# A change to a kernel

A Trainium2 kernel in raw Bass. Each change is traced through the code before it is run; then its result is given, and at the end why.

## The inputs

From the reference program:

~~~python
D_MODEL = 1024
BATCH = 1
SEQ = 256
DEPTH = 2
GRID_W = 64
CTX_LEN = 256
N_MIXERS = 2
N_SUB = 3
D_FF = 2816
MACARON_W = 0.5
NORM_EPS = 1e-6
GDN_DK = 128
GDN_DV = 128
GDN_HEADS = D_MODEL // GDN_DV
GDN_CONV = 5
GDN_CHUNK = 64
GDN_IN = 4 * D_MODEL + 4 * GDN_HEADS
DIFF_HD = 64
DIFF_VD = 2 * DIFF_HD
DIFF_HEADS = D_MODEL // DIFF_VD
DIFF_IN = 3 * D_MODEL
Q_BLOCK = 128
ROPE_BASE = 10000.0
N_GDN = (DEPTH + 1) // 2
N_DIFF = DEPTH // 2
kernel_name = 'hybrid_gdn_diffattn_macaron_dit'
F32 = jnp.float32
_drawn_inputs = setup_inputs
def setup_inputs(seed: int = 0) -> dict:
    key = jax.random.key(seed)
    ks = jax.random.split(key, 24)
    nrm = jax.random.normal
    D = D_MODEL
    dt = jnp.exp(jax.random.uniform(ks[12], (N_GDN, 2, GDN_HEADS), F32, math.log(1e-3), math.log(1e-1)))
    return {
        'x': nrm(ks[0], (BATCH, SEQ, D), F32),
        'c': nrm(ks[1], (BATCH, D), F32),
        'ctx': nrm(ks[2], (BATCH, CTX_LEN, D), F32),
        'c_ctx': nrm(ks[3], (D,), F32),
        'w_mod': nrm(ks[4], (DEPTH, D, N_SUB * 3 * D), F32) * (0.5 * D ** -0.5),
        'b_mod': nrm(ks[5], (DEPTH, N_SUB * 3 * D), F32) * 0.02,
        'norm_pre': 1.0 + 0.02 * nrm(ks[6], (DEPTH, N_SUB, D), F32),
        'norm_post': 1.0 + 0.02 * nrm(ks[7], (DEPTH, N_SUB, D), F32),
        'ffn_w_in': nrm(ks[8], (DEPTH, 2, D, 2 * D_FF), F32) * D ** -0.5,
        'ffn_w_out': nrm(ks[9], (DEPTH, 2, D_FF, D), F32) * D_FF ** -0.5,
        'gdn_w_in': nrm(ks[10], (N_GDN, D, GDN_IN), F32) * D ** -0.5,
        'gdn_conv': nrm(ks[11], (N_GDN, GDN_CONV, 3 * D), F32) * GDN_CONV ** -0.5,
        'gdn_A_log': jnp.log(jax.random.uniform(ks[13], (N_GDN, 2, GDN_HEADS), F32, 1.0, 16.0)),
        'gdn_dt_bias': dt + jnp.log(-jnp.expm1(-dt)),
        'gdn_o_gain': 1.0 + 0.02 * nrm(ks[14], (N_GDN, GDN_DV), F32),
        'gdn_w_out': nrm(ks[15], (N_GDN, D, D), F32) * D ** -0.5,
        'diff_w_in': nrm(ks[16], (N_DIFF, D, DIFF_IN), F32) * D ** -0.5,
        'diff_lambda': nrm(ks[17], (N_DIFF, 4, DIFF_HD), F32) * 0.1,
        'diff_subln': 1.0 + 0.02 * nrm(ks[18], (N_DIFF, DIFF_VD), F32),
        'diff_w_out': nrm(ks[19], (N_DIFF, D, D), F32) * D ** -0.5,
    }
def setup_inputs(seed=0):
    import zlib
    import numpy as np
    out = dict(_drawn_inputs(seed))
    spreads = {}
    factors = {'norm_pre': 4.066,
     'norm_post': 5.508,
     'gdn_o_gain': 8.0,
     'diff_lambda': 5.719,
     'diff_subln': 8.0}
    for name, (base, spread) in spreads.items():
        noise = np.random.default_rng([zlib.crc32(name.encode()), seed]).standard_normal(out[name].shape)
        drawn = base * np.exp(spread * noise) if base else spread * noise
        out[name] = __import__('jax').numpy.asarray(drawn.astype(out[name].dtype))
    for name, factor in factors.items():
        out[name] = (out[name] * factor).astype(out[name].dtype)
    return out
~~~

## The kernel

This version passes the check below. Parts that the changes do not touch are left out, as marked.

~~~python
import math
from contextlib import ExitStack, contextmanager
import numpy as np
import concourse.bass as bass
from concourse import mybir
F32 = mybir.dt.float32
ALU = mybir.AluOpType
ACT = mybir.ActivationFunctionType
AX_X = mybir.AxisListType.X
ds = bass.ds
P = 128
D = 1024
KC = D // P
LAT = 256
CTX = 256
TOK = CTX + LAT
DFF = 2816
FC = DFF // P
# ... lines 19 to 38 left out
SUBS = [("ffn", 0, 0), ("gdn", 0, 1), ("ffn", 0, 2), ("ffn", 1, 0), ("diff", 1, 1), ("ffn", 1, 2)]
# ... lines 40 to 44 left out
N_SUMS = 7
MOD_FIRST = 2
MOD_EARLY = [2, 3]
MOD_PE = 4
MOD_LOOP = {0: 4, 2: 9, 3: 14}
MOD_LATE = {0: 8, 2: 13}
STEPS = [((0,), (1, 2)), ((3,), (4,)), ((5,), (6, 7)), ((), ())]
LATE_STEPS = {1: ((0,), (1, 2)), 2: ((3,), (4, 5)), 4: ((6,), (7,))}
SIDES = 2 * KC // 2
# ... lines 54 to 59 stand in the diff
def pre_event(n, v):
    return 2 * n + (1 - v) if n < 5 else 10
def halves_before(n):
    return SPLIT.index(n) * SIDES + (PAIRS - IN_FAST if n else 0)
def sums_before(n):
    return SPLIT.index(n) * 8 + (4 if n else 0)
INTO = (2, 3, 5)
POST_ONES = [post_event(n - 1, 0) for n in INTO]
PRE_ONES = [pre_event(n, 0) for n in INTO]
# ... lines 69 to 105 left out
    at, places = 0, {}
# ... lines 107 to 127 left out
SEMAPHORES = """
 consts_landed rows_landed ctx_landed x_landed lam_landed unit_started mod_taken
 rows_turned params_ready x_turned x_updated cond_ready banks_set pads_zeroed
 m_rows_copied m_turned m_ready m_scaled m_summed
 acc_done acc_freed scales_ready
# ... lines 133 to 141 left out
 ab_turned b_sigmoid a_abs a_exp g_ready G_summed G_exp head_closed
# ... lines 143 to 153 left out
def hybrid_backbone(nc, x, c, ctx_in, c_ctx, w_mod, b_mod, norm_pre, norm_post, ffn_w_in, ffn_w_out,
# ... lines 155 to 165 left out
    with ExitStack() as ctx:
        def sb(name, shape):
            return ctx.enter_context(nc.sbuf_tensor(name, shape, F32))
        S = {name: ctx.enter_context(nc.semaphore(name)) for name in SEMAPHORES}
        w_landed = [ctx.enter_context(nc.semaphore(f"w_landed{i}")) for i in range(SLOTS)]
        m_landed = [ctx.enter_context(nc.semaphore(f"m_landed{i}")) for i in range(MSLOTS)]
        bank = ctx.enter_context(nc.psum_tensor("bank", [P, 8, 512], F32))
        cst = sb("cst", [P, n_const])
        xs = sb("xs", [P, KC, TOK])
        hs = sb("hs", [P, KC, TOK])
        big = sb("big", [P, 4 * KC, TOK])
# ... lines 177 to 183 left out
        post_scale = sb("post_scale", [P, len(SUBS), 2, KC])
# ... lines 185 to 208 left out
        flat_big = big[:, :, :].rearrange("p a b -> p (a b)")
        flat_hs = hs[:, :, :].rearrange("p a b -> p (a b)")
        carve = Carver(room, ROOM)
        sg = carve(2, TOK)
        sq = carve(2, TOK)
        ssq = carve(TOK)
# ... lines 215 to 341 left out
        side = [slice(CTX, TOK), slice(0, CTX)]
        block = ctx.enter_context(nc.Block())
        def slot(s, k, width):
            return ring[:, s % SLOTS, 0:k * width].rearrange("p (k n) -> p k n", k=k)
# ... lines 346 to 380 left out
        def _(sp):
# ... lines 382 to 404 left out
            def load(w, unit, s, k, width, at, rows=P):
                sp.wait_ge(S["unit_started"], unit + 1)
                sp.dma_start(slot(s, k, width), w[:, ds(at, width)].rearrange("(k p) n -> p k n", p=rows)
                             ).then_inc(w_landed[s % SLOTS], 16)
            for n, (kind, l, j) in enumerate(SUBS):
                u = unit0[n]
                if kind == "ffn":
# ... lines 412 to 418 left out
                    uo = u + FC
# ... lines 420 to 427 left out
                else:
                    w_in, w_out = (gdn_w_in[0], gdn_w_out[0]) if kind == "gdn" else (diff_w_in[0], diff_w_out[0])
                    parts = [0, D, 2 * D, 3 * D] if kind == "gdn" else [D, 0, 2 * D]
                    uo = u
# ... lines 432 to 447 left out
        def _(pool):
# ... lines 449 to 488 left out
            pool.wait_ge(S["head_closed"], 1)
            delta_round(0, None, None, None)
            rounds(delta_round)
            pool.wait_ge(S["head_closed"], HEADS + 1)
            mod_loads(9, 9, 1, 2)
            pool.wait_ge(S["head_closed"], HEADS + 2)
            for h in range(HEADS):
                of("attn_root", h, 1, 1)
                nc.gpsimd.tensor_tensor(big[:, h + 3 * KC, 0:LAT], oat[h % 2], rat[h % 2], ALU.mult).then_inc(S["head_closed"], 1)
        @block.tensor
        def _(pe):
# ... lines 500 to 526 left out
            def unit_wait(unit, s):
                s %= SLOTS
                pe.wait_ge(w_landed[s], (unit - s) * (16 // SLOTS) + 16)
            def group(g, r, w, rhs, cols=TOK, rows=P, starts=False, ready=None):
                pe.wait_ge(S["acc_freed"], g + 1)
                n_k = w.shape[1]
                for k in range(n_k):
# ... lines 534 to 536 left out
                    if k == 0 and starts:
                        last.then_inc(S["unit_started"], 1)
                last.then_inc(S["acc_done"], 1)
            def post_sum(e):
# ... lines 541 to 544 left out
                if e in POST_ONES:
                    mm(bank[:, 6, LAT:TOK], ones, ssq[:, at:at + LAT], start=True, stop=True).then_inc(S["post_sum"], 1)
# ... lines 547 to 610 left out
            for n, (kind, l, j) in enumerate(SUBS):
                u0, g0 = unit0[n], group0[n]
# ... lines 613 to 615 left out
                def first_four():
                    e = post_event(n - 1, 0)
                    p = pre_event(n, 0)
                    def half(q, cols, v):
                        g = g0 + q
                        w = slot(u0 + q // 2, KC, 256)[:, :, (q % 2) * P:(q % 2 + 1) * P]
                        for k in range(KC):
                            if q == 0:
                                pe.wait_ge(S["h_ready"], pre_event(n, v) * KC + k + 1)
                            last = mm(bank[:, g % 4, cols], w[:, k, :], hs[:, k, cols], start=(k == 0), stop=(k == KC - 1),
                                      skip_group_check=True)
                            if k == 0 and (v, q) in ((1, 0), (0, 2)):
                                last.then_inc(S["unit_started"], 1)
# ... lines 629 to 633 left out
                    for q in range(4):
                        if q % 2 == 0:
                            unit_wait(u0 + q // 2, u0 + q // 2)
                        pe.wait_ge(S["acc_freed"], g0 + q + 1)
# ... lines 638 to 641 left out
                    for q in range(4):
                        half(q, side[0], 0).then_inc(S["acc_done"], 1)
                if n in SPLIT:
# ... lines 645 to 664 left out
                    def ahead_p1(j, between=None):
                        if j % 2 == 0:
                            unit_wait(u0 + j, u0 + j)
                        pe.wait_ge(S["acc_freed"], g0 + j + 1)
# ... lines 669 to 682 left out
                    def pair(j, c, short=False, sum_of=None, turn_of=None):
# ... lines 684 to 692 left out
                        else:
                            if jj == 0:
                                unit_wait(u0 + j, u0 + c)
# ... lines 696 to 723 left out
                    def last_two(j, c, freed):
# ... lines 725 to 730 left out
                        product(z, t4w[c // 2], jj, a22, False, first="unit_started" if freed else None).then_inc(S["prod4_done"], 1)
# ... lines 732 to 751 left out
                    uo, go, made_o = u0 + FC, g0, halves_before(n)
                    def out_product(p, b, w, rhs, start, done, frees=False):
                        for k in range(FH):
                            last = mm(bank[:, (go + b) % 4, 0:P], w[:, k, :], rhs[:, k, :], start=start and k == 0,
                                      stop=(k == FH - 1), skip_group_check=True)
                            if k == 0 and frees:
                                last.then_inc(S["unit_started"], 1)
                            if k == 1 and p == SIDES - 1 and done == "out4_done":
                                last.then_inc(S["acc_done"], 2 * KC)
# ... lines 761 to 805 left out
                if n == 5:
                    uo, go = u0 + FC, g0
                    def out_group(at, q, v, cols):
                        g = go + q
                        unit = uo + q
                        unit_wait(unit, unit)
                        pe.wait_ge(S["acc_freed"], g + 1)
                        w = slot(unit, FC, P)
                        for k in range(FC):
# ... lines 815 to 821 left out
                            if k == 0:
                                last.then_inc(S["unit_started"], 1)
                        last.then_inc(S["acc_done"], 1)
                if kind != "ffn":
                    first_four()
                if kind == "gdn":
                    def in_group(unit, jj, g):
                        if jj == 0:
                            unit_wait(unit, unit)
# ... lines 831 to 839 left out
                    def in_product(c, b, w, rhs, start, done, frees=False):
                        for k in range(KC // 2):
                            last = mm(bank[:, (g0 + b) % 4, 0:LAT], w[:, k, :], rhs[:, k, :], start=start and k == 0,
                                      stop=(k == KC // 2 - 1), skip_group_check=True)
                            if k == 0 and frees:
                                last.then_inc(S["unit_started"], 1)
                            if k == 1 and c == PAIRS - 1 and done == "out4_done":
                                last.then_inc(S["acc_done"], 2 * (PAIRS - IN_FAST) + 1)
# ... lines 848 to 856 left out
                    def in_pair(c):
                        i, x = c - IN_FAST, c % 2
                        b11, b21, t3, b22 = in_weights(c)
                        unit_wait(in_unit(c), in_unit(c))
                        if i < 2:
                            pe.wait_ge(S["acc_freed"], g0 + 5 + i)
# ... lines 863 to 868 left out
                        else:
                            pe.wait_ge(S["acc_freed"], g0 + 7)
# ... lines 871 to 878 left out
                        else:
                            pe.wait_ge(S["acc_freed"], g0 + 8)
# ... lines 881 to 883 left out
                    uz, gz = u0 + 13, g0 + 25
                    def early_gate(i):
                        if i % 2 == 0:
                            unit_wait(uz + i // 2, uz + i // 2)
                        w = slot(uz + i // 2, KC, 256)[:, :, (i % 2) * P:(i % 2 + 1) * P]
                        for k in range(KC):
                            last = mm(bank[:, GATE_BANK[i], :], w[:, k, :], hs[:, k, :], start=(k == 0), stop=(k == KC - 1))
                            if k == 0 and i == 2:
                                last.then_inc(S["unit_started"], 1)
                        last.then_inc(S["acc_done"], 1)
# ... lines 894 to 904 left out
                    for c in range(IN_FAST, PAIRS):
                        in_pair(c)
                        if c == IN_FAST:
                            unit_wait(ua, ua)
                            pe.wait_ge(S["m_ready"], 9)
                            w_ab = slot(ua, KC, 4 * HEADS)
                            for k in range(KC):
                                last = mm(bank[0:4 * HEADS, 5, :], w_ab[:, k, :], hs[:, k, :], start=(k == 0), stop=(k == KC - 1))
# ... lines 913 to 933 left out
                    def late_gate(i, half):
                        unit, g = uz + i // 2, gz + i
                        if half == 0:
                            if i % 2 == 0:
                                unit_wait(unit, unit)
                            pe.wait_ge(S["acc_freed"], g + (2 if i < 6 else 3))
                        w = slot(unit, KC, 256)[:, :, (i % 2) * P:(i % 2 + 1) * P]
                        for k in range(4 * half, 4 * half + 4):
                            last = mm(bank[:, 2 + i % 2, :], w[:, k, :], hs[:, k, :], start=(k == 0), stop=(k == KC - 1),
                                      skip_group_check=True)
                            if k == 0 and i % 2 == 0:
                                last.then_inc(S["unit_started"], 1)
                        if half:
                            last.then_inc(S["acc_done"], 1)
                    def gram_pair(n):
                        of("bounded", n, 2, 2)
                        for t in range(NC):
                            last = mm(bank[:, 6 + t // 2, (t % 2) * 256:(t % 2) * 256 + 256].rearrange("p (a b) -> p a b", a=2),
                                      big[:, n + KC, ch[t]], big[:, n:n + KC + 1:KC, ch[t]], start=True, stop=True)
                        last.then_inc(S["grams"], 1)
                    def spread_blocks(n):
                        of("rows_spread", n, 2, 2)
                        if n > 2:
                            of("head_closed", n - 3, 1, 2)
# ... lines 958 to 1012 left out
                    def turn_k(g, n):
# ... lines 1014 to 1017 left out
                        for t in range(NC):
                            last = turn(bank[:, 7, ch[t]], big[:, g + KC, ch[t]], ident)
                        last.then_inc(S["k_turned"], 1)
                    def turn_v(g, n):
# ... lines 1022 to 1025 left out
                        for t in range(NC):
                            last = turn(bank[:, 6, ch[t]], big[:, g + 2 * KC, ch[t]], ident)
                        last.then_inc(S["v_turned"], 1)
                    def state_keys(h, st):
                        for d in range(2):
                            of("s_updated", h, 6, 2 * (st - 1) + d + 1)
                            mm(bank[:, 2 + d, 0:P], big[:, h + KC, ch[WALK[d][st]]], state[:, d, :], start=True, stop=True
                               ).then_inc(S["ks_done"], 1)
                    def new_values(h, st):
                        for d in range(2):
# ... lines 1036 to 1038 left out
                            elif d == 0:
                                if h == 0:
                                    pe.wait_ge(S["acc_freed"], gz + KC - 1 + 5)
                                of("v_scaled", h, 1, 1)
                                of("y_updated", h, 2 * n_lev, 2 * n_lev)
                            mm(bank[:, 2 + d, P:2 * P], yy[h % 2][:, d, ch[t]],
                               r0[:, d, :] if st else big[:, h + 2 * KC, ch[t]], start=True, stop=True).then_inc(S["w_done"], 1)
# ... lines 1046 to 1057 left out
                            if st < NC - 1:
                                mm(bank[:, 2 + d, 2 * P:3 * P], ktok[h % 2][:, ch[t]], vs[:, d, :], start=True, stop=True
                                   ).then_inc(S["s_done"], 1)
                            last = mm(o[:, ch[t]], decay[h % 3][:, d, ch[t]], vo[:, d, :], start=(st == 0 and d == 0),
                                      stop=(st == NC - 1 and d == 1))
                        if st == NC - 1:
                            last.then_inc(S["o_done"], 1)
                    def turn_out(f):
                        of("o_scaled", f, 1, 1)
# ... lines 1067 to 1075 stand in the diff
                            elif h is not None:
                                new_values(h, 0)
                            if g is not None:
                                level_p1(g, q)
                            if g == 0 and q:
                                late_gate(4 + q, 0)
                            if n is not None and q == 3:
# ... lines 1083 to 1088 stand in the diff
                                late_gate(4 + q, 1)
                            if n is not None and q == 0:
                                gram_pair(n)
                            if f is not None and q == 2:
                                turn_out(f)
                            if g is not None and q == 3:
                                turn_v(g, n)
                                turn_k(g, n)
                            if h is not None:
# ... lines 1098 to 1104 left out
                    pe.wait_ge(S["y21_added"], SIDES + PAIRS - IN_FAST)
                    early_gate(2)
                    pe.wait_ge(S["y12_copied"], SIDES + PAIRS - IN_FAST)
                    early_gate(3)
                    spread_blocks(0)
                    late_gate(4, 0)
                    late_gate(4, 1)
                    pe.wait_ge(S["head_closed"], 1)
# ... lines 1113 to 1122 stand in the diff
                if kind == "diff":
                    def turn_back(i):
                        pe.wait_ge(S["acc_freed"], g0 + i + 1 + 4)
                        if i > 1:
                            pe.wait_ge(S["rotated"], i - 1)
                        x = big[:, KC + i, CTX:TOK] if i < KC else big[:, i - KC, 0:LAT]
                        mm(bank[:, 4 + i % 2, 0:LAT], k_("rot"), x, start=True, stop=True).then_inc(S["turned_back"], 1)
                    for i in range(2):
                        turn_back(i)
                    for part in range(2):
                        for r in range(4):
                            if part == 0 and r < 2:
                                continue
                            ux = u0 + part * 4 + r
                            unit_wait(ux, ux)
                            for jj in range(2):
                                g = g0 + part * 8 + 2 * r + jj
                                rhs = (lambda k: hs[:, k, CTX:TOK]) if part == 1 else (lambda k: hs[:, k, :])
                                group(g, g, slot(ux, KC, 256)[:, :, jj * P:(jj + 1) * P], rhs,
                                      cols=LAT if part == 1 else TOK, starts=(jj == 0))
                                turn_back(part * 8 + 2 * r + jj - 2)
                    for r in range(4):
                        ux = u0 + 8 + r
                        unit_wait(ux, ux)
                        for t in range(NC):
                            g = g0 + 16 + 4 * r + t
                            pe.wait_ge(S["acc_freed"], g + 1)
                            for k in range(KC):
                                last = mm(bank[:, g % 4, 0:256], hs[:, k, t * P:(t + 1) * P], slot(ux, KC, 256)[:, k, :],
                                          start=(k == 0), stop=(k == KC - 1))
                                if k == 0 and t == 0:
                                    last.then_inc(S["unit_started"], 1)
                            last.then_inc(S["acc_done"], 1)
# ... lines 1156 to 1159 left out
                    def scores(n, ts):
                        for t in ts:
                            for m in range(2):
# ... lines 1163 to 1165 left out
                                mm(bank[:, 4 + 2 * t + m, :], big[rows, n, t * P:(t + 1) * P], big[rows, n + KC, :],
# ... lines 1167 to 1188 left out
                    pe.wait_ge(S["head_closed"], HEADS + 2)
                    pe.wait_ge(S["acc_freed"], g0 + 32 + 4)
# ... lines 1191 to 1200 left out
                    pe.wait_ge(S["head_closed"], 2 * HEADS + 2)
                    uo, go = u0 + 12, g0 + 32
                    def out_group(at, q, v, cols):
                        r = q // 2
                        unit_wait(uo + r, uo + r)
                        group(go + q, go + q, slot(uo + r, KC, 256)[:, :, (q % 2) * P:(q % 2 + 1) * P],
                              lambda k: big[:, 3 * KC + k, 0:LAT], cols=LAT, starts=(q % 2 == 0))
# ... lines 1208 to 1224 left out
                elif n < 4:
                    e, p = post_event(n, 1), pre_event(n + 1, 1)
                    chain = {0: lambda: post_sum(e), 1: lambda: post_spread(e), 4: lambda: pre_sum(p), 5: lambda: pre_spread(p)}
                    for q in range(KC):
                        out_group(0, q, 1, side[1])
                    for q in range(KC):
                        out_group(1, q, 0, side[0])
                        chain.get(q, nothing)()
                elif n == 4:
                    for q in range(KC):
                        out_group(0, q, 0, side[0])
# ... lines 1236 to 1238 left out
                else:
# ... lines 1240 to 1245 left out
                    for q in range(KC):
# ... lines 1247 to 1250 left out
                        if q:
                            pe.wait_ge(S["acc_freed"], go + q + 4)
                            turn_row(hs, 5, q - 1)
                    post_sum(post_event(n, 0))
                    pe.wait_ge(S["acc_freed"], go + KC + 4)
                    pe.wait_ge(S["xy_copied"], 2 * KC - 1)
                    turn_row(hs, 5, KC - 1)
        @block.scalar
        def _(act):
            fn = nc.scalar.activation
            steps = Steps(act, S["act_steps"])
            def inv_root(dst, src, eps, scale):
                steps.link(fn(dst, src, ACT.Ln, bias=eps, scale=scale))
                return fn(dst, dst, ACT.Exp, scale=-0.5)
# ... lines 1265 to 1267 left out
            def post_rooted(e):
# ... lines 1269 to 1272 left out
                fn(rt[:, 0:2], bank[:, 6, 0:2], ACT.Sqrt, bias=eps_col[:, 0:1], scale=1.0 / D).then_inc(S["post_rooted"], 1)
            def x_squares(p, v, js):
                for jx in js:
# ... lines 1276 to 1278 left out
                    fn(squares(p, jx), xs[:, 2 * jx:2 * jx + 2, side[v]], ACT.Square
                       ).then_inc(S["x_squared"], 1)
            def pre_rooted(p):
# ... lines 1282 to 1285 left out
                fn(rt[:, 4:6], bank[:, 7, 0:2], ACT.Sqrt, bias=eps_col[:, 0:1], scale=1.0 / D).then_inc(S["pre_rooted"], 1)
            def affine(n, v, ks, after=0):
# ... lines 1288 to 1290 left out
                for k in ks:
                    act.wait_ge(S["h_scaled"], p * 4 + k // 2 + 1)
                    fn(hs[:, k, side[v]], hs[:, k, side[v]], ACT.Identity, bias=modv[:, m, v, k:k + 1],
                       scale=pre_scale[:, n, v, k:k + 1]).then_inc(S["h_ready"], 1 + (after if k == ks[-1] else 0))
            def copy_p1(n, j):
                act.wait_ge(S["prod1_done"], SPLIT.index(n) * FC + j + 1)
                width = split_of(n)[0]
                fn(p1c[j][:, 0:width], bank[:, (group0[n] + j) % 4, 0:width], ACT.Copy).then_inc(S["p1_copied"], 1)
# ... lines 1299 to 1309 left out
            for n, (kind, l, j) in enumerate(SUBS):
                g0 = group0[n]
                if n in SPLIT:
# ... lines 1313 to 1317 left out
                    def copy_u4(j, c):
                        act.wait_ge(S["prod5_done"], before + j + 1)
                        fn(u4c[c % 2][:, 0:width], x_bank(c), ACT.Copy).then_inc(S["u4_copied"], 1)
# ... lines 1321 to 1323 left out
                    def pair(j, c, short=False):
                        if not short or c:
                            copy_u4(j - 1, c + 3)
                        if not short:
                            act.wait_ge(S["prod1_done"], before + j + 1)
                            fn(p1c[c][:, 0:width], x_bank(c), ACT.Copy).then_inc(S["p1_copied"], 1)
# ... lines 1330 to 1337 left out
                        fn(u2c[c % 2][:, 0:width], x_bank(c), ACT.Copy).then_inc(S["u2_copied"], 1)
# ... lines 1339 to 1353 left out
                    go = g0
                if kind == "gdn":
# ... lines 1356 to 1366 left out
                    def decays(n):
                        for d in range(2):
                            of("bounded", n, 2, d + 1)
                            fn(decay[n % 3][:, d, :], decay[n % 3][:, d, :], ACT.Exp, scale=-1.0).then_inc(S["decays_done"], 1)
                    def take_tile(u):
                        act.wait_ge(S["acc_done"], g0 + u + 1)
                        fn(conv_in[:, u, :, PAD:PAD + LAT], bank[:, (g0 + u) % 4, :].rearrange("p (s t) -> p s t", s=2),
                           ACT.Copy).then_inc(S["acc_freed"], 1)
                    def conv_silu(u):
                        act.wait_ge(S["conv_done"], u + 1)
                        fn(big[:, u, :], convs[:, u % 2, :], ACT.Silu).then_inc(S["qkv_ready"], 1)
                    def gates_after(c):
                        if c == KC - 2:
# ... lines 1380 to 1385 left out
                            steps.link(fn(gate_t[:, 1, :], gate_t[:, 1, :], ACT.Exp, scale=-1.0))
# ... lines 1387 to 1397 left out
                    def square(u):
# ... lines 1399 to 1401 left out
                        fn(qk_sq[u % 2], big[:, u, :], ACT.Square).then_inc(S["qk_squared"], 1)
                    def in_bank(c):
                        return bank[:, (g0 + c % 2) % 4, 0:LAT]
                    def copy_c12(c):
                        act.wait_ge(S["out3_done"], SIDES + c - IN_FAST + 1)
                        act.wait_ge(S["conv_done"], 2 * c - 2)
                        fn(conv_in[:, 2 * (c % 2) + 1, 0, PAD:PAD + LAT], in_bank(c), ACT.Copy).then_inc(S["y12_copied"], 1)
# ... lines 1409 to 1413 left out
                    for c in range(IN_FAST, PAIRS):
# ... lines 1415 to 1418 left out
                        fn(in_p1[c % 2], in_bank(c), ACT.Copy).then_inc(S["o1_copied"], 1)
                        if i == 1:
                            act.wait_ge(S["ab_done"], 1)
                            fn(ab[0:32, :], bank[0:32, 5, :], ACT.Copy).then_inc(S["ab_copied"], 1)
# ... lines 1423 to 1431 left out
                        fn(in_u2[c % 2], in_bank(c), ACT.Copy).then_inc(S["o2_copied"], 1)
# ... lines 1433 to 1436 left out
                        fn(in_u4[c % 2], in_bank(c), ACT.Copy).then_inc(S["o4_copied"], 1)
# ... lines 1438 to 1444 left out
                    fn(pack[:, F_ROOT, 0:HEADS * NC], k_sum, ACT.Exp, scale=0.5).then_inc(S["k_root"], 1)
# ... lines 1446 to 1449 left out
                    def gate_exp(i):
                        g = gz + i
                        act.wait_ge(S["acc_done"], g + 1)
                        if i > 1:
                            act.wait_ge(S["acc_freed"], g + 3)
                        steps.link(fn(gate_e[i % 2], bank[:, (2 + i % 2) if i > 3 else GATE_BANK[i], :], ACT.Exp, scale=-1.0))
                        steps.link(fn(gate_e[i % 2], gate_e[i % 2], ACT.Ln, bias=eps_col[:, 2:3]))
                        fn(gate_e[i % 2], gate_e[i % 2], ACT.Exp, scale=-1.0).then_inc(S["gate_exp"], 1)
                    def in_place(full, small, d, r):
                        return fn(chunks(full[quarter_rows[r], d, :])[:, :, quarter_rows[r]],
                                  small[quarter_rows[r], :].rearrange("p (t c) -> p t c", t=NC), ACT.Copy)
# ... lines 1461 to 1470 left out
                    def copy_t(g):
                        for d in range(2):
                            r, o = quarters(d, d)
                            of("t_done", g, 2, d + 1)
                            fn(chunks(tt_[quarter_rows[o], d, :])[:, :, quarter_rows[r]],
                               bank[quarter_rows[o], d, 3 * P:4 * P].rearrange("p (t c) -> p t c", t=NC), ACT.Copy, scale=-1.0
                               ).then_inc(S["t_copied"], 1)
                    def copy_k(g):
                        of("k_turned", g, 1, 1)
                        fn(ktok[g % 2], bank[:, 7, :], ACT.Copy).then_inc(S["k_copied"], 1)
                    def scale_v(g):
                        of("v_turned", g, 1, 1)
                        for t in range(NC):
                            last = fn(big[:, g + 2 * KC, ch[t]], bank[:, 6, ch[t]], ACT.Copy, scale=k_root(g, t))
                        last.then_inc(S["v_scaled"], 1)
                    def scale_new(h, st):
                        for d in range(2):
                            t = WALK[d][st]
                            of("w_done", h, 2 * NC, 2 * st + d + 1)
                            if st < NC - 1:
                                fn(vs[:, d, :], bank[:, 2 + d, P:2 * P], ACT.Copy, scale=col(F_TAIL, d, t, h))
                            fn(vo[:, d, :], bank[:, 2 + d, P:2 * P], ACT.Copy, scale=col(F_BETA, d, t, h)
                               ).then_inc(S["vo_done"], 1)
                    def root_out(f):
                        of("o_done", f, 1, 1)
                        for t in range(NC):
                            last = fn(o_sq[:, ch[t]], bank[:, 4 + f % 2, ch[t]], ACT.Square, accum_out=ssq_o[:, t:t + 1])
                        steps.link(last)
                        for t in range(NC):
                            last = fn(root_o[:, t:t + 1], ssq_o[:, t:t + 1], ACT.Ln, bias=q_term(f, t), scale=1.0 / P)
                        steps.link(last)
                        steps.link(fn(root_o, root_o, ACT.Exp, scale=-0.5))
                    def scale_out(f):
                        for t in range(NC):
                            last = fn(o_tok[:, ch[t]], bank[:, 4 + f % 2, ch[t]], ACT.Copy, scale=root_o[:, t:t + 1])
# ... lines 1506 to 1527 left out
                    act.wait_ge(S["head_closed"], 1)
# ... lines 1529 to 1531 left out
                    go = g0 + 33
                if kind == "diff":
                    for q in range(KC):
                        g = g0 + q
                        act.wait_ge(S["acc_done"], g + 1)
                        fn(big[:, KC + q, :], bank[:, g % 4, :], ACT.Copy).then_inc(S["acc_freed"], 1)
                    for q in range(KC):
                        g = g0 + KC + q
                        act.wait_ge(S["acc_done"], g + 1)
                        fn(big[:, q, 0:LAT], bank[:, g % 4, 0:LAT], ACT.Copy).then_inc(S["acc_freed"], 1)
                    for r in range(4):
                        for t in range(NC):
                            g = g0 + 16 + 4 * r + t
                            act.wait_ge(S["acc_done"], g + 1)
                            fn(v_rows[:, t, r * 256:(r + 1) * 256], bank[:, g % 4, 0:256], ACT.Copy).then_inc(S["acc_freed"], 1)
# ... lines 1547 to 1551 left out
                    def exps(n, ks):
                        st = stat[n % 2]
                        for k in ks:
                            of("max_done", n, 4, k + 1)
                            fn(probs[n % 2][:, k, :], bank[:, 4 + k, :], ACT.Exp, bias=st[:, 4 + k:5 + k], scale=HALF ** -0.5,
                               accum_out=st[:, 8 + k:9 + k]).then_inc(S["probs_done"], 1)
                    def copy_a(h, ts):
                        for t in ts:
# ... lines 1560 to 1562 left out
                            fn(at_[:, :, t * P:(t + 1) * P], bank[:, 2 + t, :].rearrange("p (k q) -> p k q", k=NC),
                               ACT.Copy).then_inc(S["a_copied"], 1)
                    def leave(h):
                        of("attn_done", h, 1, 1)
                        if h > 1:
                            act.wait_ge(S["head_closed"], h + (HEADS + 1))
                        fn(oat[h % 2], bank[:, h % 2, 0:LAT], ACT.Copy, scale=lamv[:, 6:7])
                        fn(rat[h % 2], bank[:, h % 2, 0:LAT], ACT.Square).then_inc(S["attn_squared"], 1)
# ... lines 1571 to 1574 left out
                    act.wait_ge(S["head_closed"], HEADS + 2)
                    for h in range(HEADS):
                        more = h + 1 < HEADS
                        copy_a(h, (0,))
                        if h:
                            root(h - 1)
                        copy_a(h, (1,))
                        if more:
                            exps(h + 1, range(4))
                        leave(h)
                    root(HEADS - 1)
                    go = g0 + 32
# ... lines 1587 to 1598 stand in the diff
                else:
                    nc.scalar.preload_act_table(ACT.Sqrt)
                act.wait_ge(S["scales_ready"], 2 * n + 2)
                if n in FAST:
                    e, ahead, made_o = post_event(n, 1), pre_event(n + 1, 1), halves_before(n)
                    def out_bank(p):
                        return bank[:, (go + p % 2) % 4, 0:P]
                    def squared(p, q):
# ... lines 1607 to 1610 left out
                        fn(sq[:, q % 2, side[v]] if q else ssq[:, side[v]], hs[:, q, side[v]], ACT.Square
                           ).then_inc(S["out_squared"], 1)
                        last = fn(hs[:, q, side[v]], hs[:, q, side[v]], ACT.Copy, scale=post_scale[:, n, v, q:q + 1])
                        if p == SIDES - 2 and q % 2 == 0:
                            last.then_inc(S["acc_freed"], 13)
                        if p == SIDES - 1:
                            last.then_inc(S["acc_freed"], 2 if q % 2 else 1)
                    for p in range(SIDES + 1):
                        done = made_o + p
                        if p < SIDES:
# ... lines 1621 to 1623 left out
                            fn(o1c[p % 2], out_bank(p), ACT.Copy).then_inc(S["o1_copied"], 1)
                        if p == 6:
                            x_squares(ahead, 1, (2, 3))
                        if p:
                            v, r = 1 - (p - 1) // (KC // 2), (p - 1) % (KC // 2)
                            act.wait_ge(S["out3_done"], done)
                            fn(hs[:, 2 * r, side[v].start:side[v].start + P], out_bank(p - 1), ACT.Copy).then_inc(S["y12_copied"], 1)
# ... lines 1631 to 1635 left out
                        if p < SIDES:
# ... lines 1637 to 1639 left out
                            fn(o2c[p % 2], out_bank(p), ACT.Copy).then_inc(S["o2_copied"], 1)
# ... lines 1641 to 1651 left out
                            fn(o4c[p % 2], out_bank(p), ACT.Copy).then_inc(S["o4_copied"], 1)
# ... lines 1653 to 1693 left out
        def _(dve):
            v_ = nc.vector
            steps = Steps(dve, S["dve_steps"])
            v_.memset(eps_col[:, 0:1], EPS).then_inc(S["unit_started"], SLOTS - 2)
# ... lines 1698 to 1707 left out
            def copy_x(v):
                for jx in range(4):
                    dve.wait_ge(S["x_turned"], 4 * (1 - v) + jx + 1)
                    v_.tensor_copy(xs[:, 2 * jx:2 * jx + 2, side[v]],
# ... lines 1712 to 1750 left out
            def scales_post(n):
                kind, l, j = SUBS[n]
                m, at = l * 9 + j * 3, l * 24 + j * KC
                dve.wait_ge(S["m_ready"], m + 3)
                v_.scalar_tensor_tensor(post_scale[:, n], modv[:, m + 2], 0.5 if kind == "ffn" else 1.0,
# ... lines 1756 to 1762 left out
            def update(e, v):
# ... lines 1764 to 1770 left out
                for jx in range(5):
                    if jx < 4:
                        y = hs[:, 2 * jx:2 * jx + 2, side[v]]
                        v_.tensor_tensor(y, y, r, ALU.mult).then_inc(S["y_scaled"], 1)
                    if jx:
                        y = hs[:, 2 * jx - 2:2 * jx, side[v]]
                        x_ = xs[:, 2 * jx - 2:2 * jx, side[v]]
# ... lines 1778 to 1792 left out
            def h_scale(p, v):
# ... lines 1794 to 1800 left out
                for jx in range(4):
                    v_.tensor_tensor(hs[:, 2 * jx:2 * jx + 2, side[v]], xs[:, 2 * jx:2 * jx + 2, side[v]], r, ALU.mult
# ... lines 1803 to 1868 left out
            v_.memset(lamv[:, 7:8], 0.0).then_inc(S["acc_freed"], 4)
# ... lines 1870 to 1877 left out
            v_.memset(lamv[:, 7:8], 0.0).then_inc(S["unit_started"], 1)
# ... lines 1879 to 1881 left out
            for n, (kind, l, j) in enumerate(SUBS):
                g0 = group0[n]
                if n in SPLIT:
                    fast = SPLIT.index(n)
                    before, u0 = fast * FC, unit0[n]
# ... lines 1887 to 1961 left out
                if n in FAST:
                    uo, go, made_o = u0 + FC, g0, halves_before(n)
# ... lines 1964 to 2038 left out
                if kind == "gdn":
# ... lines 2040 to 2051 left out
                    def conv(u, between=None):
                        c = u // 2
                        i = c - IN_FAST
                        if i < 0:
                            dve.wait_ge(S["acc_freed"], g0 + 4 + u + 1)
# ... lines 2057 to 2098 left out
                    def token_fields():
# ... lines 2100 to 2113 left out
                        v_.tensor_scalar(pack[:, F_NEG, :], gate_t[:, 7, :], -1.0, None, ALU.mult).then_inc(S["head_closed"], 1)
# ... lines 2115 to 2155 left out
                    for c in range(IN_FAST, PAIRS + 1):
                        if c > IN_FAST:
                            add_in_c21(c - 1)
                        if c == PAIRS:
                            dve.wait_ge(S["y21_added"], SIDES + PAIRS - IN_FAST)
                            dve.wait_ge(S["y12_copied"], SIDES + PAIRS - IN_FAST)
                            v_.memset(lamv[:, 7:8], 0.0).then_inc(S["acc_freed"], 2 * (PAIRS - IN_FAST) + 1)
# ... lines 2163 to 2235 left out
                    def rest(h, st):
                        for d in range(2):
                            t = WALK[d][st]
                            of("ks_done", h, 6, 2 * (st - 1) + d + 1)
                            v_.scalar_tensor_tensor(r0[:, d, :], bank[:, 2 + d, 0:P], col(F_NEG, d, t, h),
                                                    big[:, h + 2 * KC, ch[t]], ALU.mult, ALU.add).then_inc(S["r_done"], 1)
# ... lines 2242 to 2252 left out
                    def gate_scale(i):
                        of("gate_exp", i, 1, 1)
                        v_.scalar_tensor_tensor(big[:, 3 * KC + i, :], bank[:, (2 + i % 2) if i > 3 else GATE_BANK[i], :],
                                                cond_col[:, 16:17], gate_e[i % 2], ALU.mult, ALU.mult).then_inc(S["acc_freed"], 1)
                    def close(f):
                        of("o_turned", f, 1, 1)
                        v_.tensor_tensor(big[:, f + 2 * KC, :], bank[:, 4 + f % 2, :], big[:, f + 3 * KC, :], ALU.mult
                                         ).then_inc(S["head_closed"], 1)
                    def delta_round(n, g, h, f):
# ... lines 2262 to 2286 left out
                        if n == 1:
                            dve.wait_ge(S["acc_done"], gz + KC)
# ... lines 2289 to 2304 left out
                    go = g0 + 33
                if kind == "diff":
                    def rotary(i):
                        x = big[:, KC + i, CTX:TOK] if i < KC else big[:, i - KC, 0:LAT]
                        dve.wait_ge(S["acc_freed"], g0 + i + 1 + 4)
# ... lines 2310 to 2321 left out
                    v_.tensor_scalar(lamv[:, 6:7], cond_col[:, 17:18], 1.0 - LAM_INIT, None, ALU.mult
                                     ).then_inc(S["head_closed"], 1)
# ... lines 2324 to 2346 left out
                    go = g0 + 32
                if kind != "ffn":
                    dve.wait_ge(S["head_closed"], HEADS + 1 if kind == "gdn" else 2 * HEADS + 2)
# ... lines 2350 to 2480 left out
~~~

## The check

Each version is built for the chip and then run in the instruction-level simulator with its race detector on. The run must end, and the outputs must be finite and agree with the reference within bounds. A version can fail by a data race, a semaphore race, a deadlock, NaN or inf, wrong values, a read of memory that it has not written, or a refusal by the build. The simulator fills memory that was never written with NaN and refuses most reads of bytes that still belong to an earlier tile.

## Change 1, to the kernel above

~~~diff
--- before.py
+++ after.py
@@ -54,6 +54,8 @@
 PAIRS = 3 * KC // 2
 IN_FAST = 2
 GATE_BANK = [0, 2, 3, 1]
+EARLY_BANK = [1, 6, 7, 0]
+EARLY_HEADS = 6
 SHARED = 6
 def post_event(n, v):
     return 2 * n + (1 - v) if n < 4 else n + 4
@@ -1067,9 +1069,22 @@
                         for t in range(NC):
                             last = turn(bank[:, 4 + f % 2, ch[t]], o_tok[:, ch[t]], ident)
                         last.then_inc(S["o_turned"], 1)
+                    uo, go = u0 + 17, g0 + 33
+                    def out_tile(q):
+                        return slot(uo + q // 2, KC, 256)[:, :, (q % 2) * P:(q % 2 + 1) * P]
+                    def out_early(q, heads):
+                        if heads[0] == 0:
+                            unit_wait(uo + q // 2, uo + q // 2)
+                            pe.wait_ge(S["head_closed"], 1 + EARLY_HEADS)
+                        for k in heads:
+                            mm(bank[:, EARLY_BANK[q], 0:LAT], out_tile(q)[:, k, :], big[:, 2 * KC + k, side[1]],
+                               start=(k == 0), stop=False, skip_group_check=True)
                     def delta_round(n, g, h, f):
                         if n is not None:
                             spread_decays(n)
+                        if g is None and h is None:
+                            out_early(2, range(EARLY_HEADS))
+                            out_early(3, range(EARLY_HEADS))
                         for q in range(n_lev):
                             if h is not None and q:
                                 state_keys(h, q)
@@ -1083,6 +1098,8 @@
                                 spread_blocks(n)
                             if h is not None and q:
                                 new_values(h, q)
+                            if g is None and h is not None:
+                                out_early(q // 2, range(q % 2 * EARLY_HEADS // 2, (q % 2 + 1) * EARLY_HEADS // 2))
                             if g is not None:
                                 level_y(g, q)
                             if g == 0 and q:
@@ -1113,10 +1130,18 @@
                     pe.wait_ge(S["acc_freed"], gz + 3 + 5)
                     rounds(delta_round)
                     pe.wait_ge(S["head_closed"], HEADS + 1)
-                    uo, go = u0 + 17, g0 + 33
                     def out_group(at, q, v, cols):
                         r = q // 2
                         unit_wait(uo + r, uo + r)
+                        if at == 0 and q < len(EARLY_BANK):
+                            pe.wait_ge(S["acc_freed"], go + q + 1)
+                            for k in range(EARLY_HEADS, KC):
+                                last = mm(bank[:, EARLY_BANK[q], 0:LAT], out_tile(q)[:, k, :], big[:, 2 * KC + k, cols],
+                                          start=False, stop=(k == KC - 1), skip_group_check=True)
+                                if q == 0 and k == EARLY_HEADS:
+                                    last.then_inc(S["unit_started"], 1)
+                            last.then_inc(S["acc_done"], 1)
+                            return
                         group(go + at * KC + q, go + q, slot(uo + r, KC, 256)[:, :, (q % 2) * P:(q % 2 + 1) * P],
                               lambda k: big[:, 2 * KC + k, cols], cols=LAT,
                               starts=(q == 0) if at == 0 else (q % 2 == 0 and q > 0))
@@ -1587,12 +1612,13 @@
                 def evacuate(at, q, v):
                     g, e = go + at * KC + q, post_event(n, v)
                     chunk = q
+                    acc = bank[:, EARLY_BANK[q] if kind == "gdn" and at == 0 and q < len(EARLY_BANK) else g % 4, 0:LAT]
                     act.wait_ge(S["acc_done"], g + 1)
                     if q > 2:
                         act.wait_ge(S["ssq_added"], e * (KC - 1) + q - 2)
-                    fn(sq[:, q % 2, side[v]] if q else ssq[:, side[v]], bank[:, g % 4, 0:LAT], ACT.Square
+                    fn(sq[:, q % 2, side[v]] if q else ssq[:, side[v]], acc, ACT.Square
                        ).then_inc(S["out_squared"], 1)
-                    fn(hs[:, chunk, side[v]], bank[:, g % 4, 0:LAT], ACT.Copy, scale=post_scale[:, n, v, chunk:chunk + 1]
+                    fn(hs[:, chunk, side[v]], acc, ACT.Copy, scale=post_scale[:, n, v, chunk:chunk + 1]
                        ).then_inc(S["acc_freed"], 1)
                 if n == 4:
                     nc.scalar.preload_act_table_set("natural_log_exp_and_others")
~~~

### Trace

1. The hunks, in order.
 - Constants `EARLY_BANK = [1, 6, 7, 0]` and `EARLY_HEADS = 6` are added.
 - In the PE's gdn part, `uo, go = u0 + 17, g0 + 33` moves up. `out_tile` and `out_early` are new, reading ring slots and `big[:, 2*KC+k, 0:256]` and writing banks 1, 6, 7, 0 with new waits on `w_landed` and `head_closed`. `delta_round` calls tiles 2 and 3 when g and h are both None.
 - In the q loop, tiles 0 and 1 are called when g is None and h is not.
 - `out_group` finishes tiles 0 to 3 of at=0 with heads 6 and 7, touching `acc_freed`, `unit_started` and `acc_done`.
 - ACT's `evacuate` reads `acc`, whose bank is `EARLY_BANK[q]` for those tiles.

2. Which rounds fire? Pool calls `delta_round(0, None, None, None)` and then `rounds(delta_round)`, so the shared `rounds` does not repeat n=0. PE goes from `pe.wait_ge(S["head_closed"], 1)` directly to the `acc_freed` wait and `rounds`. With n, g, h, f one round apart and HEADS = 8, the rounds are (1,0,-,-), ..., (-,7,6,5), (-,-,7,6), (-,-,-,7). The body of `rounds` is left out. A g=None, h=None round at the start would wait for `head_closed` 7 too soon, but Pool's separate call makes that reading untenable. So h=7 triggers tiles 0 and 1, and f=7 triggers tiles 2 and 3.

3. Do the head ranges cover every k once? `late_gate(4 + q, ...)` for g=0 and q=1..3 must give gates 5 to 7, so n_lev is 4. In the h=7 round, q=0 gives tile 0 range(0,3), q=1 tile 0 range(3,6), q=2 tile 1 range(0,3), q=3 tile 1 range(3,6). The last round gives tiles 2 and 3 range(6). `out_group` adds k=6 and 7. Each tile has exactly one start at k=0 and one stop at k=7.

4. Are the heads written when read? `token_fields` makes `head_closed` 1 and each `close(f)` adds 1 on the same DVE queue. A value of 7 means heads 0 to 5 are closed, and `close` is what writes `big[:, f + 2*KC, :]`. Later rounds touch only heads 6 and 7 there (`scale_v`, `rest` and `new_values` take their own head). Heads 6 and 7 are read after `pe.wait_ge(S["head_closed"], HEADS + 1)`. Columns: early reads use `side[1]`, and n=1 takes the `n < 4` branch, `out_group(0, q, 1, side[1])`. Both are 0:256.

5. Can the wait for 7 deadlock? It first stands in round h=7, q=0. `close(5)` needs `o_turned` 6, which PE issues in the preceding round (f=5, q==2). Levels of g=7 are also issued by PE in that round. DVE's exact order is left out, but its round with f=5 has inputs from PE rounds already issued. No cycle shows.

6. Weights. `uz = u0 + 13` with four gate units ends at u0+16, so uo = u0+17 is next. A load of unit u waits for `unit_started` >= u+1. DVE gives SLOTS-2 plus 1 initially, and starts through uo-1 have been counted by `late_gate(6, 0)`. The count is then SLOTS-1+uo, so units up to uo+SLOTS-2 may load. Early work needs uo and uo+1, hence SLOTS >= 3. The at=0 pass keeps four units with only uo started, so it already needs SLOTS >= 4. `unit_wait` stands at heads[0]==0 of tiles 0, 1, 2 and 3; tile 0's second half reuses a landed slot. No increment frees uo early: uo is released only when at=1, q=2 starts uo+1. The moved increment, at q=0, k=6, is still one and releases only uo-1, long finished.

7. Bank 1, first written in the h=7 round, q=0. Earlier users are gate 3 (`GATE_BANK[3]=1`), in products and the levels of g. Gate 3 closes by `pe.wait_ge(S["acc_freed"], gz + 3 + 5)`. The levels close because `new_values(7, 0)` precedes `out_early` and waits `of("y_updated", h, 2 * n_lev, 2 * n_lev)`, all updates for head 7. `copy_t(7)` reads bank d earlier in that chain; the wait linking it is left out, but the y updates consume levels that follow it.

8. Bank 6, written at q=2 of that round. Its last user is `turn_v(7)`, read by `scale_v(7)`; `of("v_scaled", h, 1, 1)` in `new_values(7, 0)` closes it. Bank 7, written in the final round, was read by `copy_k(7)`. The h=7 state products read `ktok[1]`, which that copy writes, so PE must wait for it by then (the line is among those left out). ACT also runs the copy ahead of `scale_new(7, ...)`, and the Trainium skill's PSUM page calls that queue strict FIFO. Bank 0 is closed as bank 1 was.

9. Does anything clear or overwrite the open sums? The PSUM page says a start clears the written bits of the whole 2 KiB bank in the quadrants written. With n and g None, no spreads, grams, turns of k or v, or levels are issued. The remaining printed matmuls use banks 2 and 3 (`state_keys`, `new_values`, state update) and 4 + h%2 or 4 + f%2 (output and `turn_out`). Banks 1, 6, 7 and 0 stay untouched, so the bits set by heads 0 to 5 remain and heads 6 and 7 add to them.

10. Do tiles 4 to 7, in bank g%4, meet an early tile not yet evacuated? This depends on go%4. An ffn counts 2*KC = 16 groups (ACT frees 13+1+2, and `go = g0`), so g0 for n=1 is 16 if counting begins at 0. Independently, `early_gate(3)` in bank 1 waits for `y12_copied`, whose last bank is `(g0 + 11 % 2) % 4`; that equals 1 for g0%4 = 0. So go%4 = 1.
 - Tile 4: bank 1, waits `acc_freed` go+5, which with 4 initial counts means tile 0 is evacuated. Bank 1 was tile 0's.
 - Tile 5: bank 2; tile 6: bank 3. No early tile lies there.
 - Tile 7: bank 0, waits go+8, so tile 3, the holder of bank 0, is evacuated.
 The at=1 tiles begin in bank 1 and wait for tiles 4 onward, as their banks require.

11. Is bank 6 or 7 reused by the norm chain too soon? `post_sum(e)` comes after `out_group(1, 0, ...)`. By then `out_group(0, 5)` has waited for tile 1's evacuation and `out_group(0, 6)` for tile 2's. Both banks are free of readers.

12. ACT side. `evacuate` waits `acc_done` g+1; the new branch increments once per tile after k=7, so counts match. The `kind == "gdn" and at == 0` test leaves diff and ffn on g%4. Square and Copy both read the same `acc`. The new branch's `acc_freed` waits go+q+1 for q<4 are met by the gate evacuations, 4+go in total. Operands are fp32 128x128 by 256 columns, within one bank, legal for PE.

13. Weighing. No fault was found. The riskiest access is the early start in bank 1 while head 7's level products may still be read; it is closed by the full `y_updated` wait in `new_values(7, 0)`. Next is tile 7 meeting tile 3 in bank 0, closed by `acc_freed` go+8 with go%4 = 1. Residual doubt lies in the omitted `rounds` body and the `k_copied` wait. The forecast is a pass.

Verdict before the run: it passes the check (chance of passing: 88 in 100).

### Result

The version passed the check. It also gave the right result on a Trainium2 chip.

## Why change 1 passed

A near version failed with a data race:

~~~text
PsumBankConflict: PSUM bank conflict (core 0): Activation READ(bank) and the earlier PE WRITE(bank) both use PSUM bank 1, partitions 0-31, and nothing orders them: the earlier instruction is PE instruction #3960 and engine Activation is only synchronized with PE instructions through #3950.
Prior Instruction I-5384 :  PE Matmult out=[dt.float32@bank_set+512:[[4096, 128], [1, 256]]] in=[dt.float32@big_set+10752:[[16384, 128], [1, 256]], dt.float32@ring_set+4096:[[11264, 128], [1, 128]]] start_tensor_calc=False stop_tensor_calc=False tile_size=(128, 128) tile_position=(0, 0) 
[cut]
~~~

From that version to this one:

~~~diff
--- before.py
+++ after.py
@@ -55,5 +55,5 @@
 IN_FAST = 2
 GATE_BANK = [0, 2, 3, 1]
-EARLY_BANK = [0, 1, 6, 7]
+EARLY_BANK = [1, 6, 7, 0]
 EARLY_HEADS = 6
 SHARED = 6
~~~

The easiest place to break is the hand-over from the early tiles, in `EARLY_BANK`, to tiles 4 to 7, which `group` puts in bank `g % 4`. Its `acc_freed` wait for tile 4 guarantees only that tile 0 has been evacuated. Tile 4 goes to bank 1, so tile 0 must be the one held there. `EARLY_BANK = [1, 6, 7, 0]` does that, and also gives bank 0 to tile 3, whose evacuation tile 7 waits for.

In the near version, `[0, 1, 6, 7]` put tile 1 in bank 1. The message's write is at `bank_set+512`, which is bank 1. Its operand `big_set+10752` is 21 × 512, so `2 * KC + k` gives k = 5. Its weights, `ring_set+4096`, are 2816 + 1280: slot 1, k = 5, the even tile of a unit. Tile 1 is odd, so this is tile 4's k = 5 product. The ACT read is then likely `evacuate` of tile 1. Ten products, 2 + 2 for tiles 2 and 3 and six of tile 4, also fit #3950 to #3960. The rule, in the message and on the Trainium skill's PSUM page, is that two engines must be ordered by bank and 32-partition quadrant, whatever the columns.

The trace in hindsight. The forecast was right. Step 10 decided it: tile 4 waits for tile 0 and "Bank 1 was tile 0's"; tile 7 waits for tile 3 in bank 0. Step 10 took g0 for this block as 16 "if counting begins at 0", since `group0` is left out; the near version's bank 1 address agrees with go % 4 = 1. Step 2 rested on the unseen body of `rounds`, step 5 on DVE's unseen order, step 7 on the unseen wait behind `copy_t`, and step 8 on an unseen `k_copied` wait. The pass under the race detector settles these doubts for the simulator; the chip gave the right result as well.

To carry over. When some accumulation tiles move to a custom list of PSUM banks while later ones keep `g % 4` and a running count of freed tiles, check for each later tile that the last evacuation its wait guarantees covers the tile now held in its bank.
